# A change to a kernel

A Trainium2 kernel in raw Bass. Each change is traced through the code before it is run; then its result is given, and at the end why.

## The inputs

From the reference program:

~~~python
D_MODEL = 1024
BATCH = 1
SEQ = 512
DEPTH = 1
POOL_WIDTH = D_MODEL // 2
POOL_GROUPS = 4
POOL_GROUP_WIDTH = POOL_WIDTH // POOL_GROUPS
POOL_WINDOWS = (2, 4, 8, 16)
CONV_WIDTH = D_MODEL // 2
CONV_KERNEL = 31
N_BRANCHES = 2
IN_WIDTH = POOL_WIDTH + 2 * CONV_WIDTH + N_BRANCHES * D_MODEL
PEER_HEADS = 8
PEER_KEY_DIM = 256
PEER_HALF_DIM = PEER_KEY_DIM // 2
N_KEYS = 128
N_EXPERTS = N_KEYS * N_KEYS
PEER_TOPK_HALF = 16
PEER_TOPK = 16
PEER_CHUNK = 128
N_MOD = 6
EPS = 1e-6
HEAD_DIM = 64
N_DIFF_HEADS = (D_MODEL // 2) // (2 * HEAD_DIM)
N_DIL_HEADS = (D_MODEL // 2) // HEAD_DIM
DIFF_WIDTH = N_DIFF_HEADS * 2 * HEAD_DIM
DIL_WIDTH = N_DIL_HEADS * HEAD_DIM
MIX_WIDTH = DIFF_WIDTH + DIL_WIDTH
D_FF = 256 * ((8 * D_MODEL // 3 + 255) // 256)
DILATED_CONFIGS = ((128, 1), (512, 4), (2048, 16))
NUM_BUCKETS = 32
MAX_DISTANCE = 2048
N_BIAS_COLS = 2 * N_DIFF_HEADS + N_DIL_HEADS
Q_BLOCK = 128
_drawn_inputs = setup_inputs
def setup_inputs(seed=0):
    out = dict(first_inputs(seed))
    for name, value in second_inputs(seed + 1).items():
        if name != "x":
            out[name + "_2"] = value
    return out
def setup_inputs(seed=0):
    import zlib
    import numpy as np
    out = dict(_drawn_inputs(seed))
    spreads = {}
    factors = {'ada_b': 4.127,
     'norm1_g': 4.018,
     'b_in': 8.0,
     'pool_scale': 5.26,
     'dw_bias': 21.537,
     'conv_ln_g': 13.855,
     'conv_ln_b': 60.373,
     'norm2_g': 10.03,
     'lambda_q1_2': 2.762,
     'lambda_k2_2': 7.878,
     'ffn2_norm_2': 3.183}
    for name, (base, spread) in spreads.items():
        noise = np.random.default_rng([zlib.crc32(name.encode()), seed]).standard_normal(out[name].shape)
        drawn = base * np.exp(spread * noise) if base else spread * noise
        out[name] = __import__('jax').numpy.asarray(drawn.astype(out[name].dtype))
    for name, factor in factors.items():
        out[name] = (out[name] * factor).astype(out[name].dtype)
    return out
~~~

## The kernel

This version passes the check below. Parts that the changes do not touch are left out, as marked.

~~~python
import math
from contextlib import ExitStack
from itertools import cycle
import numpy as np
import concourse.bass as bass
from concourse import mybir
F32 = mybir.dt.float32
F32R = mybir.dt.float32r
U32 = mybir.dt.uint32
ALU = mybir.AluOpType
ACT = mybir.ActivationFunctionType
AX_X = mybir.AxisListType.X
P = 128
S = 512
D = 1024
KT = D // P
# ... lines 17 to 26 left out
EXPERT_TILES = N_KEYS
# ... lines 28 to 30 left out
D_FF = 256 * ((8 * D // 3 + 255) // 256)
FT = D_FF // P
DH = 64
DIFF_HEADS = 4
DIL_HEADS = 8
N_MAPS = 2 * DIFF_HEADS + DIL_HEADS
LAM0 = 0.8 - 0.6 * math.exp(-0.3 * 0)
EPS = 1e-6
NEG = -1.0e30
BIAS_L = 640
# ... lines 41 to 44 left out
UP_PER_HEAD = 5
KEPT_BACK = 68
BIAS_HEAD = 2
BIAS_PARTS = 8
# ... lines 49 to 71 left out
class Lane:
    def __init__(self, engine):
        self.engine, self.seen = engine, {}
    def wait_ge(self, sem, value):
        if value > self.seen.get(sem.name, 0):
            self.seen[sem.name] = value
            self.engine.wait_ge(sem, value)
# ... lines 79 to 82 left out
def program(nc, t, ctx):
    def sb(name, shape, dt=F32, stack=ctx):
        return stack.enter_context(nc.sbuf_tensor(name, shape, dt))
    sm = {}
    def semaphores(names):
        for name in names.split():
            sm[name] = ctx.enter_context(nc.semaphore(name))
    semaphores("cols_in const_in x_in pool_w_in keys_in table_in att_in bias_out chunk_out0 chunk_out1 g_in0 g_in1 g_in2 out_done")
    semaphores(" ".join(f"gelu_kept{i}" for i in range(GELU_SLOTS)))
    semaphores(" ".join(f"gelu_in{i}" for i in range(GELU_SLOTS)))
    semaphores(" ".join(f"row_in{i}" for i in range(ROWS)))
    semaphores(" ".join(f"raw_in{i}" for i in range(RAW_SLOTS)))
# ... lines 95 to 106 stand in the diff
    ones = sb("ones", [P, P])
    iota128 = sb("iota128", [P, P])
    iota16 = sb("iota16", [P, TOPK])
    cols = sb("cols", [P, N_COLS])
    window_fix = sb("window_fix", [P, CT, PAD_POOL])
    mod = sb("mod", [P, 48])
    c_act = sb("c_act", [P, KT])
    gain1 = sb("gain1", [P, KT])
    gain2 = sb("gain2", [P, KT])
    gain_f = sb("gain_f", [P, KT])
    subln = sb("subln", [P, 1])
    eps = sb("eps", [P, 1])
    x = sb("x", [P, KT, S])
    h_hi = sb("h_hi", [P, KT, S], F32R)
    h_lo = sb("h_lo", [P, KT, S], F32R)
    tmp = sb("tmp", [P, 4, S])
    spare = sb("spare", [P, 3 * S])
    sq = spare[:, 0:2 * S].rearrange("p (a s) -> p a s", a=2)
    rstd_2 = spare[:, 2 * S:3 * S]
    buckets = spare[0:DH, 0:2 * BIAS_L].rearrange("p (a x) -> p a x", a=2)
    table = spare[0:DH, 2 * BIAS_L:2 * BIAS_L + N_MAPS]
    rstd = sb("rstd", [P, S])
    sq_sum = sb("sq_sum", [P, S])
# ... lines 130 to 180 left out
    y_all = sb("y_all", [P, DT, D], stack=peer)
    peer.close()
    ffn = ExitStack()
    f_hi = sb("f_hi", [P, FT, S], F32R, stack=ffn)
    f_lo = sb("f_lo", [P, FT, S], F32R, stack=ffn)
# ... lines 186 to 188 left out
    v_nat = sb("v_nat", [P, TT, D], stack=att)
    bias = sb("bias", [P, 4, S], stack=att)
    mult = sb("mult", [P, S], stack=att)
    lam = sb("lam", [P, 8], stack=att)
    stat = sb("stat", [P, 2 * TT * N_MAPS], stack=att)
# ... lines 194 to 199 stand in the diff
    def col(name, k, w=1):
        base, width = COLS[name]
        assert k + w <= width
        return cols[:, base + k:base + k + w]
    def modc(part, k, w=1):
        return mod[:, part * KT + k:part * KT + k + w]
    stream, slab_of = [], {}
    def plan(name, slabs, key=None):
        for n in slabs:
            if key:
                slab_of[key, n] = sum(1 for s in stream if s[1])
            stream.append((t[name][n], key))
# ... lines 212 to 228 left out
    tile_order = list(range(KEPT_BACK, EXPERT_TILES)) + list(range(KEPT_BACK))
# ... lines 230 to 265 left out
    def tensor_program():
# ... lines 267 to 427 left out
        for i, b in enumerate(tile_order):
            if b >= KEPT_BACK and b + 1 < EXPERT_TILES:
# ... lines 430 to 433 left out
            for tt in range(DT):
                for half in range(2):
                    tokens, wide = slice(tt * P, (tt + 1) * P), slice(half * S, (half + 1) * S)
# ... lines 437 to 446 left out
        def swiglu(f, ready):
            for n in range(FT):
                event = FT * f + n + 1
                pair = claim(turn, "ffn_g", event, sm["ffn_g"], event), claim(turn, "ffn_u", event, sm["ffn_u"], event)
                if n == 0:
                    project_both(slab_of[f"gate_up{f}", 0], *pair, h_hi, h_lo, ready)
                else:
                    for half in range(2):
                        project(slab_of[f"gate_up{f}", 2 * n + half], pair[half], h_hi, h_lo, range(KT), ready)
                if n == 0:
                    norm_ones(2 if f == 0 else 5)
                if n == 2 and f == 0:
                    norm_ones(3)
            block, k = 0, slab_of[f"ffn_down{f}", 0]
            for n in range(KT):
                bank = claim(turn, "ffn_down", KT * f + n, sm["x_ffn"], KT * f + n + 1)
                for j in range(FT):
                    pe.wait_ge(*lo_event[k + block // SLAB])
                    pe.wait_ge(sm["f_lo"], FT * f + j + 1)
                    s, cut = (k + block // SLAB) % SPLIT_SLOTS, slice(block % SLAB * P, (block % SLAB + 1) * P)
                    three(bank[:], w_hi[:, s, cut], w_lo[:, s, cut], f_hi[:, j, :], f_lo[:, j, :], j == 0, j == FT - 1)
# ... lines 468 to 470 left out
        def mixed_ready(kt):
            return (sm["h_lo_pool"], kt // 3 + 1) if kt % 3 == 2 else (sm["h_lo"], 3 * KT + kt - kt // 3 + 1)
        for half in range(2):
            four = [claim(turn, "value", half * TT + tt, sm["v_out"], half * TT + tt + 1) for tt in range(TT)]
            for kt in range(KT):
                k = slab_of["value", 16 + half * 4 + kt // 2]
                pe.wait_ge(*lo_event[k])
                pe.wait_ge(*mixed_ready(kt))
                wide = slice(kt % 2 * S, (kt % 2 + 1) * S)
                for tt in range(TT):
                    cut = slice(tt * P, (tt + 1) * P)
                    three(four[tt][:], h_hi[:, kt, cut], h_lo[:, kt, cut], w_hi[:, k % SPLIT_SLOTS, wide], w_lo[:, k % SPLIT_SLOTS, wide],
# ... lines 483 to 494 left out
        def unit_scores(n):
            head, qt = units[n]
            width = (qt + 1) * P
            for mid in maps_of(head):
                qi, ki, off, _ = maps[mid]
                pe.wait_ge(sm["qk_out"], qk_place[qi] + 1)
                pe.wait_ge(sm["qk_out"], qk_place[ki] + 1)
# ... lines 502 to 513 left out
        def head_values(head):
# ... lines 515 to 522 left out
            pe.wait_ge(sm["v_out"], 2 * TT)
# ... lines 524 to 526 left out
        def sub_norms():
            for c in range(DIFF_HEADS):
# ... lines 529 to 531 left out
                te.matmul(bank[:], ones[:], tmp[:, c, :], start=True, stop=True).then_inc(sm["sub_mm"], 1)
# ... lines 533 to 553 left out
        for n in range(KT):
            if n == 0:
                pair = [claim(turn, "out2", i, sm["x_att"], i + 1) for i in range(2)]
                project_both(slab_of["out2", 0], *pair, h_hi, h_lo, o_ready)
            elif n > 1:
                project(slab_of["out2", n], claim(turn, "out2", n, sm["x_att"], n + 1), h_hi, h_lo, range(KT), o_ready)
        swiglu(1, h_ready(3 * KT + 6))
        norm_ones(6)
    def scalar_program():
        se = nc.scalar
        ac = Lane(se)
        next_hi = [0]
        def ahead(u):
            while next_hi[0] < min(u + SPLIT_SLOTS, n_slabs):
                k = next_hi[0]
                next_hi[0] += 1
                i = raw_of[k]
                ac.wait_ge(sm[f"raw_in{i % RAW_SLOTS}"], 16 * (i // RAW_SLOTS + 1))
# ... lines 572 to 584 stand in the diff
                    ac.wait_ge(sm["square_add"], k - 2)
            else:
                before = KT - 1 + (n - 1) * (KT - 2)
                if k > 2:
                    ac.wait_ge(sm["square_add"], before + k - 2)
# ... lines 590 to 599 stand in the diff
        ac.wait_ge(sm["cols_in"], 16)
        se.activation(c_act[:], col("c", 0, 8), ACT.Sigmoid).then_inc(sm["c_sig"], 1)
        se.dma_start(x[:], t["x"]).then_inc(sm["x_in"], 16)
        ac.wait_ge(sm["x_in"], 16)
        for k in range(KT):
            square(0, k)
        ac.wait_ge(sm["pads"], 1)
        norm_root(0, rstd)
        ahead(0)
        ac.wait_ge(sm["mod"], 2)
        for k in range(KT):
            ac.wait_ge(sm["scaled"], k + 1)
            se.activation(h_hi[:, k, :], tmp[:, k % 4, :], ACT.Identity, bias=modc(0, k)).then_inc(sm["h_hi"], 1)
        se.dma_start(pool_w[:], t["pool_w"]).then_inc(sm["pool_w_in"], 16)
        for c in range(CT):
            ahead(slab_of["in", c])
            ac.wait_ge(*done_slab("in", c))
            se.activation(p_pad[:, c, PAD_POOL:], banks_of["p", c][:], ACT.Identity, bias=col("b_in", c)).then_inc(sm["p_out"], 1)
        for c in range(CT):
# ... lines 619 to 622 left out
            se.activation(a_val[:], banks_of["a", c][:], ACT.Identity, bias=col("b_in", CT + c)).then_inc(sm["a_out"], 1)
            ahead(slab_of["in", 5 + 2 * c])
            ac.wait_ge(*done_slab("in", 5 + 2 * c))
            se.activation(tmp[:, c % 2, :], banks_of["sig", c][:], ACT.Sigmoid, bias=col("b_in", 2 * CT + c)).then_inc(sm["sig_out"], 1)
        for n in range(2 * KT):
            ahead(slab_of["in", 12 + n])
            ac.wait_ge(*done_slab("in", 12 + n))
            se.activation(gates[:, n, :], banks_of["gate", n][:], ACT.Sigmoid, bias=col("b_in", 3 * CT + n)).then_inc(sm["gates"], 1)
        for c in range(CT):
            ac.wait_ge(sm["centered"], c + 1)
            if c == 0:
                ac.wait_ge(sm["square_add"], KT - 1)
            if c >= 2:
                ac.wait_ge(sm["conv_sqsum"], c - 1)
            se.activation(sq[:, c % 2, :], conv[:, c, :], ACT.Square).then_inc(sm["conv_sq"], 1)
# ... lines 638 to 643 stand in the diff
            ac.wait_ge(sm["ln_y"], c + 1)
            ac.wait_ge(sm["b_lo"], c + 1)
            se.activation(tmp[:, c, :], conv[:, c, :], ACT.Sigmoid, bias=col("conv_ln_b", c)).then_inc(sm["ln_sig"], 1)
        for c in range(CT):
            ac.wait_ge(sm["ln_out"], c + 1)
            se.copy(b_hi[:, CT + c, :], tmp[:, c, :]).then_inc(sm["b_hi"], 1)
        for n in range(KT):
            ahead(slab_of["merge", n])
            ac.wait_ge(sm["merge_add"], n + 1)
            se.copy(h_hi[:, n, :], tmp[:, n % 2 * 2, :]).then_inc(sm["m_hi"], 1)
        for n in range(KT):
            ahead(slab_of["out", n])
            ac.wait_ge(sm["x_mix"], n + 1)
            square(1, n)
        norm_root(1, rstd)
        se.dma_start(keys[:], t["keys"]).then_inc(sm["keys_in"], 16)
        ac.wait_ge(*done_slab("out", KT - 1))
        for k in range(KT):
            ac.wait_ge(sm["scaled"], KT + k + 1)
            se.activation(h_hi[:, k, :], tmp[:, k % 4, :], ACT.Identity, bias=modc(3, k)).then_inc(sm["h_hi"], 1)
        def gelu_out(b):
            s = b % GELU_SLOTS
            if GELU_SLOTS <= b < KEPT_BACK + GELU_SLOTS:
                ac.wait_ge(sm[f"gelu_kept{s}"], 16 * (b // GELU_SLOTS))
            if b >= KEPT_BACK + GELU_SLOTS:
                ac.wait_ge(sm["act_lo"], b - KEPT_BACK - GELU_SLOTS + 1)
            ac.wait_ge(*done_slab("up", b))
            se.activation(gelu[:, s, :], banks_of["up", b][:, 0:DENSE], ACT.Gelu_apprx_tanh).then_inc(sm["gelu"], 1)
            if b < KEPT_BACK:
                ac.wait_ge(sm["gelu"], b + 1)
                se.dma_start(t["gelu_scratch"][b], gelu[:, s, :]).then_inc(sm[f"gelu_kept{s}"], 16)
        def q_out(n):
            ahead(slab_of["query", n])
            if n >= 4:
# ... lines 678 to 690 stand in the diff
        q_out(1)
        for half in range(2):
            ac.wait_ge(sm["h_mm"], half + 1)
            se.copy(h_tok[:, half * S:(half + 1) * S], banks_of["h_tok", half][:]).then_inc(sm["h_tok"], 1)
        b = 0
        for h in range(HEADS):
            if h + 1 < HEADS:
                q_out(2 * h + 2)
                q_out(2 * h + 3)
            for _ in range(UP_PER_HEAD):
# ... lines 701 to 709 stand in the diff
                for kind in range(2):
                    for width, off in ((S, 0), (BIAS_L - S, S)):
                        n += 1
                        ac.wait_ge(sm["bias_mm"], n)
                        se.mul(by_dist[:, kind * BIAS_L + off:kind * BIAS_L + off + width], banks_of["bias", n - 1][0:DIL_HEADS, 0:width],
                               DH ** 0.5).then_inc(sm["bias_row"], 1)
# ... lines 716 to 720 left out
        se.copy(gate_tok[:], sel_s[:, DT].rearrange("p h k -> p (h k)")).then_inc(sm["gate_tok"], 1)
        for n in range(3):
            ac.wait_ge(sm["sel_mm"], n + 1)
            se.copy(sel_t[:, n, :], banks_of["sel", n][:, 0:DENSE]).then_inc(sm["sel_t"], 1)
# ... lines 725 to 727 left out
        def stage_out(g):
# ... lines 729 to 733 left out
            se.copy(stage_all[:, half, :, o:o + TOK4].rearrange("p b t -> p t b"),
                    banks_of["hot", g][:].rearrange("p (t b) -> p t b", t=TOK4)).then_inc(sm["staged"], 1)
# ... lines 736 to 748 left out
        def act_half(i, s):
            ac.wait_ge(sm["weighed"], i + 1)
            if i >= ACT_SLOTS:
                ac.wait_ge(*done_slab("down", tile_order[i - ACT_SLOTS]))
            se.copy(act_hi[:, i % ACT_SLOTS, :], gelu[:, s, :]).then_inc(sm["act_hi"], 1)
        def gelu_back(i):
            b, s = tile_order[i], gelu_slot(i)
# ... lines 756 to 758 left out
        def act_and_back(i):
            act_half(i, gelu_slot(i))
            after = i + GELU_SLOTS - 1
            if after < EXPERT_TILES and tile_order[after] < KEPT_BACK:
                gelu_back(after)
        chunks_out(ac)
        gelu_out(KEPT_BACK)
        for i, b in enumerate(tile_order):
            up_next = b >= KEPT_BACK and b + 1 < EXPERT_TILES
            if up_next:
                ahead(slab_of["up", b + 1])
            for n in act_at[i]:
                act_and_back(n)
            ahead(slab_of["down", b])
            if up_next:
                gelu_out(b + 1)
# ... lines 775 to 814 stand in the diff
                ac.wait_ge(sm["x_ffn"], KT * f + n + 1)
                square(4 if f == 0 else 6, n)
        swiglu(0)
        norm_root(4, rstd)
        ac.wait_ge(*done_slab("gate_up0", 43))
        for k in range(KT):
            ac.wait_ge(sm["scaled"], 2 * KT + k + 1)
            se.copy(h_hi[:, k, :], tmp[:, k % 4, :]).then_inc(sm["h_hi"], 1)
        ac.wait_ge(sm["lam"], 2)
        se.activation(lam[:, 2:4], lam[:, 0:2], ACT.Exp).then_inc(sm["lam_exp"], 1)
        for half in range(2):
            for k in range(4):
                ahead(slab_of["value", 16 + 4 * half + k])
            ac.wait_ge(*done_slab("value", 16 + 4 * half + 3))
            for tt in range(TT):
                se.copy(v_nat[:, tt, half * S:(half + 1) * S], banks_of["value", half * TT + tt][:]).then_inc(sm["v_out"], 1)
        n_blocks, qk_order = 0, [n for pair in QK_PAIRS for n in pair]
        turned, subs, given = [], iter(range(20)), 0
        def head_out(head):
            if head < DIFF_HEADS:
                ac.wait_ge(sm["value_mm"], head + 1)
                se.copy(qk_t[:, head, :], banks_of["o", head][:]).then_inc(sm["o_out"], 1)
            elif (head - DIFF_HEADS) % 2:
                pair = (head - DIFF_HEADS) // 2
                ac.wait_ge(sm["value_mm"], head + 1)
                se.copy(qk_t[:, 8 + pair, :], banks_of["o", DIFF_HEADS + pair][:]).then_inc(sm["o_out"], 1)
        def sub_step(i):
            if i < 2 * DIFF_HEADS and i % 2 == 0:
                c = i // 2
                ac.wait_ge(sm["o_out"], c + 1)
                se.activation(tmp[:, c, :], qk_t[:, c, :], ACT.Square).then_inc(sm["sub_sq"], 1)
            if i == 2 * DIFF_HEADS:
                ac.wait_ge(sm["sub_var"], DIFF_HEADS)
                se.activation(qk_t[:, DIFF_HEADS:2 * DIFF_HEADS, :], qk_t[:, DIFF_HEADS:2 * DIFF_HEADS, :], ACT.Sqrt).then_inc(sm["sub_root"], 1)
        def o_half(i):
# ... lines 850 to 857 left out
            se.copy(h_hi[:, c, :], src).then_inc(sm["o_hi"], 1)
        for n in range(len(units) + UNITS_AHEAD):
            if n >= UNITS_AHEAD:
# ... lines 861 to 867 left out
                se.copy(prob_t[:, head % 2, 0:qt + 1, qt * P:(qt + 1) * P],
                        banks_of["turn", m][:, 0:(qt + 1) * P].rearrange("p (k q) -> p k q", q=P)).then_inc(sm["turned"], 1)
# ... lines 870 to 907 left out
    def vector_program():
        ve = nc.vector
        v = Lane(ve)
        next_raw, n_ada_done = [0], [0]
        def ada_step(i):
            part, k = divmod(n_ada_done[0], KT)
# ... lines 914 to 917 left out
            if k == 0:
                if part > 1:
                    v.wait_ge(sm["ada_sum"], part - 1)
                ve.tensor_scalar(acc, w, c, None, ALU.mult).then_inc(sm["ada_step"], 1)
            else:
                v.wait_ge(sm["ada_step"], KT * part + k)
# ... lines 924 to 939 left out
        def modulate(part):
            v.wait_ge(sm["ada_sum"], part + 1)
            ve.tensor_tensor(mod[:, part * KT:(part + 1) * KT], banks_of["ada", part][:, 0:KT], col("ada_b", part * KT, KT),
                             ALU.add).then_inc(sm["mod"], 1)
        def invert(n, out):
            v.wait_ge(sm["norm_root"], n + 1)
            ve.reciprocal(out[:], out[:]).then_inc(sm["norm_inv"], 1)
        def last_square(n):
            v.wait_ge(sm["square"], KT * (n + 1))
            v.wait_ge(sm["square_add"], KT - 1 + (KT - 2) * n)
            ve.tensor_tensor(sq_sum[:], sq_sum[:], sq[:, (KT - 1) % 2, :], ALU.add).then_inc(sm["square_last"], 1)
        def normed(j, gain, shift, pool_part):
            def scale(k):
                if k >= 4:
                    v.wait_ge(sm["h_lo"], h_lo_before[j] + rest_of(k - 4))
                    if pool_part:
                        v.wait_ge(sm["h_lo_pool"], len([i for i in range(k - 3) if i % 3 == 2]))
                ve.scalar_tensor_tensor(tmp[:, k % 4, :], x[:, k, :], gain(k), rstd[:], ALU.mult, ALU.mult).then_inc(sm["scaled"], 1)
            rest_of = lambda k: len([i for i in range(k + 1) if not (pool_part and i % 3 == 2)])
            scale(0)
            for k in range(KT):
                if k + 1 < KT:
                    scale(k + 1)
                if pool_part and k % 3 == 2:
                    continue
                v.wait_ge(sm["h_hi"], h_hi_before[j] + k + 1)
                if shift is None:
                    ve.tensor_tensor(h_lo[:, k, :], tmp[:, k % 4, :], h_hi[:, k, :].bitcast(F32), ALU.subtract).then_inc(sm["h_lo"], 1)
# ... lines 968 to 973 stand in the diff
        modulate(0)
        ada_only(14)
        invert(0, rstd)
        ada_only(16)
# ... lines 978 to 980 left out
        ve.scalar_tensor_tensor(gain1[:], modc(1, 0, KT), 1.0, col("norm1_g", 0, KT), ALU.add, ALU.mult).then_inc(sm["gains"], 1)
        v.wait_ge(sm["gains"], 1)
        v.wait_ge(sm["norm_inv"], 1)
        v.wait_ge(sm["x_in"], 16)
        normed(0, lambda k: gain1[:, k:k + 1], lambda k: modc(0, k), False)
        def taps():
            for pair in ((0, 1), (2, 3)):
                for j in range(CONV_K):
                    for c in pair:
                        tap, src, acc = col("dw_kernel", c * CONV_K + j), glu[:, c, j:j + S], conv[:, c, :]
                        if j == 0:
                            v.wait_ge(sm["glu"], c + 1)
                            v.wait_ge(sm["pads"], 3)
                            ve.tensor_scalar(acc, src, tap, col("dw_bias", c), ALU.mult, ALU.add).then_inc(sm[f"tap{c}"], 1)
# ... lines 995 to 1001 left out
        for c in range(CT):
            for half in range(2):
                ahead(slab_of["in", 4 + 2 * c + half])
                if half:
                    v.wait_ge(sm["sig_out"], c + 1)
                    ve.tensor_tensor(glu[:, c, PAD_CONV:], a_val[:], tmp[:, c % 2, :], ALU.mult).then_inc(sm["glu"], 1)
# ... lines 1008 to 1021 left out
        for c in range(CT):
            ve.scalar_tensor_tensor(conv[:, c, :], banks_of["conv_sum", 0][:], -1.0 / CW, conv[:, c, :], ALU.mult, ALU.add).then_inc(
                sm["centered"], 1)
        def pool_rest(c):
            v.wait_ge(sm["b_hi"], c + 1)
            ve.tensor_tensor(b_lo[:, c, :], tmp[:, c, :], b_hi[:, c, :].bitcast(F32), ALU.subtract).then_inc(sm["b_lo"], 1)
        for c in range(CT):
            v.wait_ge(sm["pool_mm"], c + 1)
            ve.tensor_scalar(tmp[:, c, :], banks_of["pool", c][:], col("pool_scale", c), None, ALU.mult).then_inc(sm["pool_scaled"], 1)
# ... lines 1031 to 1034 left out
        ve.reciprocal(rstd[:], rstd[:]).then_inc(sm["conv_inv"], 1)
# ... lines 1036 to 1151 left out
        ve.tensor_tensor(values, e_, soft[:].unsqueeze(2).to_broadcast([P, TT * HEADS, TOPK]), ALU.mult).then_inc(sm["gated"], 1)
# ... lines 1153 to 1165 left out
        def weigh(i):
            s, n = gelu_slot(i), i // G_TILES
            src = gelu[:, s, :].rearrange("p (c t) -> p c t", t=CHUNK)
            if tile_order[i] >= KEPT_BACK:
                v.wait_ge(sm["gelu"], tile_order[i] + 1)
            else:
                v.wait_ge(sm[f"gelu_in{s}"], 16 * (tile_order[i] // GELU_SLOTS + 1))
# ... lines 1173 to 1178 left out
        def row(e):
            kind, h, j = row_order[e]
            s, n = rows[:, e % ROWS, :], h * TOPK + j
            v.wait_ge(sm[f"row_in{e % ROWS}"], 16 * (e // ROWS + 1))
            if kind == "u":
                v.wait_ge(sm["h_tok"], 3)
                ve.tensor_tensor_reduce(out=s, in0=s, in1=h_tok[:], scale=1.0, scalar=0.0, op0=ALU.mult, op1=ALU.add,
# ... lines 1186 to 1189 left out
                v.wait_ge(sm["gate_tok"], 1)
                ve.tensor_tensor(dots[:, n:n + TOPK], dots[:, n:n + TOPK], gate_tok[:, n:n + TOPK], ALU.mult).then_inc(sm["dot_weight"], 1)
                v.wait_ge(sm["dot_weight"], h + 1)
            if n == 0:
                ve.tensor_scalar(y_tok[:], s, dots[:, 0:1], None, ALU.mult).then_inc(sm["row_used"], 1)
# ... lines 1195 to 1200 stand in the diff
            ahead(slab_of["up", b])
        chunks_out(v)
        for i, b in enumerate(tile_order):
            for n in act_at[i]:
                weigh(n)
            if b >= KEPT_BACK and b + 1 < EXPERT_TILES:
# ... lines 1207 to 1216 left out
        for tt in range(DT):
            v.wait_ge(sm["blocks"], end_of[slab_of["down", tile_order[-1]]] - 2 * (DT - tt) + 2)
            ve.tensor_copy(y_all[:, tt, S:D], banks_of["y", 2 * tt + 1][:]).then_inc(sm["y_dve"], 1)
        v.wait_ge(sm["gain_f"], 1)
        v.wait_ge(sm["mod"], 6)
        def scaled_rest(j, dt, gain):
            v.wait_ge(sm["h_hi"], h_hi_before[j] + dt + 1)
            ve.scalar_tensor_tensor(h_lo[:, dt, :], x[:, dt, :], gain, h_hi[:, dt, :].bitcast(F32), ALU.mult, ALU.subtract).then_inc(sm["h_lo"], 1)
        for dt in range(KT):
            v.wait_ge(sm["y_turn"], dt + 1)
            ve.scalar_tensor_tensor(x[:, dt, :], banks_of["y_turn", dt][:], modc(5, dt), x[:, dt, :], ALU.mult, ALU.add).then_inc(sm["x_peer"], 1)
# ... lines 1228 to 1230 left out
        scaled_rest(2, KT - 1, gain_f[:, KT - 1:KT])
        def norm_in_place(name):
            for k in range(KT):
                ve.scalar_tensor_tensor(x[:, k, :], x[:, k, :], col(name, k), rstd[:], ALU.mult, ALU.mult).then_inc(
                    sm["x_norm" if name == "final_g" else "x_out"], 1)
# ... lines 1236 to 1242 stand in the diff
                ve.tensor_tensor(s, banks_of["ffn_g", event][:], scale[:], ALU.mult).then_inc(sm["ffn_g"], 1)
                v.wait_ge(*done_slab(f"gate_up{f}", 2 * n + 1))
                ve.tensor_tensor(s2, banks_of["ffn_u", event][:], scale[:], ALU.mult).then_inc(sm["ffn_u"], 1)
                v.wait_ge(sm["ffn_silu"], event)
                v.wait_ge(sm["ffn_u"], event)
# ... lines 1248 to 1275 stand in the diff
                ve.scalar_tensor_tensor(x[:, n, :], banks_of["ffn_down", KT * f + n][:], 0.5, x[:, n, :], ALU.mult, ALU.add).then_inc(sm["x_ffn"], 1)
            last_square(4 if f == 0 else 6)
        swiglu(0)
        invert(4, rstd)
        v.wait_ge(sm["norm_inv"], 5)
        normed(3, lambda k: col("mix_norm_2", k), None, True)
        v.wait_ge(sm["att_in"], 32)
        ve.tensor_tensor(lam_in[:, 0:2, :], lam_in[:, 0:2, :], lam_in[:, 2:4, :], ALU.mult).then_inc(sm["lam"], 1)
        v.wait_ge(sm["lam"], 1)
        ve.tensor_reduce(lam[:, 0:2], lam_in[:, 0:2, :], AX_X, ALU.add).then_inc(sm["lam"], 1)
        v.wait_ge(sm["lam_exp"], 1)
        ve.tensor_tensor(lam[:, 4:5], lam[:, 2:3], lam[:, 3:4], ALU.subtract).then_inc(sm["lam"], 1)
        v.wait_ge(sm["lam"], 3)
        ve.tensor_scalar(lam[:, 5:6], lam[:, 4:5], LAM0, None, ALU.add).then_inc(sm["lam"], 1)
        ve.tensor_scalar(subln[:], col("subln_gain_2", 0), 1.0 - LAM0, None, ALU.mult).then_inc(sm["lam"], 1)
        v.wait_ge(sm["lam"], 5)
        for k in range(8):
            ahead(slab_of["value", 16 + k])
        def unit_bias(n):
# ... lines 1295 to 1298 left out
            for mid in maps_of(head):
                e, bc, k = map_place(n, mid), maps[mid][3], 2 * (mid * TT + qt)
                out = probs[:, n % UNITS_AHEAD, mid % 2 if mid < 2 * DIFF_HEADS else 0, 0:width]
                v.wait_ge(sm["score_mm"], e + 1)
                v.wait_ge(sm[f"bias_in{bc % 4}"], 16 * (bc // 4 + 1))
                ve.tensor_tensor_reduce(out=out, in0=banks_of["score", e][:, 0:width], in1=bias[:, bc % 4, S - width:S], scale=DH ** -0.5,
                                        scalar=-3.0e38, op0=ALU.add, op1=ALU.max, accum_out=stat[:, k:k + 1]).then_inc(sm["biased"], 1)
                v.wait_ge(sm["biased"], e + 1)
                ve.tensor_scalar(stat[:, k:k + 1], stat[:, k:k + 1], -1.0, None, ALU.mult).then_inc(sm["neg_max"], 1)
        n_weigh = [0]
        def unit_weights(n):
# ... lines 1310 to 1314 left out
            for m, mid in enumerate(mids):
                v.wait_ge(sm["prob"], map_place(n, mid) + 1)
                if mid >= 2 * DIFF_HEADS:
                    ve.tensor_tensor_reduce(out=w[m], in0=w[m], in1=mult[:, S - width:S], scale=1.0, scalar=0.0, op0=ALU.mult,
                                            op1=ALU.add, accum_out=sums[m]).then_inc(sm["lam"], 1)
                    n_weigh[0] += 1
                    v.wait_ge(sm["lam"], 5 + n_weigh[0])
                ve.reciprocal(sums[m], sums[m]).then_inc(sm["lam"], 1)
                n_weigh[0] += 1
            v.wait_ge(sm["lam"], 5 + n_weigh[0])
            if head < DIFF_HEADS:
                ve.tensor_tensor(sums[1], sums[1], lam[:, 5:6], ALU.mult).then_inc(sm["lam"], 1)
                ve.tensor_scalar(w[0], w[0], sums[0], None, ALU.mult).then_inc(sm["lam"], 1)
                n_weigh[0] += 2
                v.wait_ge(sm["lam"], 5 + n_weigh[0])
# ... lines 1330 to 1372 left out
    def pool_program():
        ge = nc.gpsimd
        po = Lane(ge)
        next_lo = [k for k in range(n_slabs) if k in on_pool]
        def ahead(u):
            while next_lo and next_lo[0] < u + SPLIT_SLOTS:
                k = next_lo.pop(0)
                po.wait_ge(sm["w_hi"], k + 1)
                ge.tensor_tensor(w_lo[:, k % SPLIT_SLOTS, :], raw[:, raw_of[k] % RAW_SLOTS, :], w_hi[:, k % SPLIT_SLOTS, :].bitcast(F32),
                                 ALU.subtract).then_inc(sm["w_lo_pool"], 1)
        def add_squares(n):
            before = 0 if n == 0 else KT - 1 + (KT - 2) * (n - 1)
            for k in range(1, KT if n == 0 else KT - 1):
                po.wait_ge(sm["square"], KT * n + k + 1)
                po.wait_ge(sm["square_add"], before + k - 1)
                ge.tensor_tensor(sq_sum[:], sq_sum[:], sq[:, k % 2, :], ALU.add).then_inc(sm["square_add"], 1)
        ge.memset(eps[:], EPS).then_inc(sm["pads"], 1)
        add_squares(0)
        ge.memset(p_pad[:, :, 0:PAD_POOL], 0.0).then_inc(sm["pads"], 1)
        ge.memset(glu[:, :, 0:PAD_CONV], 0.0).then_inc(sm["pads"], 1)
        n_window = 0
        po.wait_ge(sm["pads"], 2)
        for c, w in enumerate(POOL_WINDOWS):
            po.wait_ge(sm["p_out"], c + 1)
            src, shift, lv, lo_col = p_pad[:, c, :], 1, 0, 0
            while shift < w:
                lo_col += shift
                dst = pooled[:, lv % 2, :]
                po.wait_ge(sm["window"], n_window)
                ge.tensor_tensor(dst[:, lo_col:], src[:, lo_col:], src[:, lo_col - shift:PAD_POOL + S - shift], ALU.add).then_inc(sm["window"], 1)
# ... lines 1403 to 1405 left out
            po.wait_ge(sm["window"], n_window)
            ge.tensor_scalar(body, src[:, PAD_POOL:], 1.0 / w, None, ALU.mult).then_inc(sm["window"], 1)
            po.wait_ge(sm["const_in"], 80)
            po.wait_ge(sm["window"], n_window + 1)
            ge.tensor_tensor(body[:, 0:PAD_POOL], body[:, 0:PAD_POOL], window_fix[:, c, :], ALU.mult).then_inc(sm["window"], 1)
            n_window += 2
            po.wait_ge(sm["window"], n_window)
            ge.tensor_tensor(body, body, p_pad[:, c, PAD_POOL:], ALU.subtract).then_inc(sm["mixed"], 1)
        for n in range(KT):
            po.wait_ge(sm["merge_p"], n + 1)
            po.wait_ge(sm["merge_c"], n + 1)
            ge.tensor_tensor(tmp[:, n % 2 * 2, :], tmp[:, n % 2 * 2, :], tmp[:, n % 2 * 2 + 1, :], ALU.add).then_inc(sm["merge_add"], 1)
        add_squares(1)
        rows_expert = {"u": t["expert_u_rows"], "v": t["expert_v"].rearrange("b p d -> (b p) d")}
        def gather(e):
            kind, h, j = row_order[e]
            n = h * TOPK + j
            po.wait_ge(sm["route"], ROUTE_OPS * (h + 1))
            if e >= ROWS:
                po.wait_ge(sm["row_used"], e - ROWS + 1)
            ge.indirect_dma_start(rows[:, e % ROWS, :], None, rows_expert[kind], bass.IndirectOffsetOnAxis(row_idx[:, n:n + 1], 0)).then_inc(
                sm[f"row_in{e % ROWS}"], 16)
        b = 0
        for h in range(HEADS):
            if h + 1 < HEADS:
                ahead(slab_of["query", 2 * h + 2])
                ahead(slab_of["query", 2 * h + 3])
# ... lines 1433 to 1438 stand in the diff
        add_squares(3)
        add_squares(4)
        ge_bias = [0]
        def load_bias(m):
            skew = bass.AP(b_dram.tensor, m * BIAS_L + P - 1, [[N_MAPS * BIAS_L - 1, P], [1, S]])
# ... lines 1444 to 1451 stand in the diff
        given = 0
        for n in range(len(units) + UNITS_AHEAD):
            if n >= O_FROM and given < len(O_ORDER) - 1:
                c = O_ORDER[given]
                given += 1
                po.wait_ge(sm["o_hi"], given)
                src = qk_t[:, c, :] if c < DIFF_HEADS else qk_t[:, 4 + c, :]
                ge.tensor_tensor(h_lo[:, c, :], src, h_hi[:, c, :].bitcast(F32), ALU.subtract).then_inc(sm["o_lo_pool"], 1)
            if n < len(units) and units[n][1] == TT - 1:
                for mid in maps_of(units[n][0]):
                    m = maps[mid][3] + 4
                    if m < N_MAPS:
                        po.wait_ge(sm["biased"], map_place(n, mid) + 1)
# ... lines 1465 to 1467 left out
    def sync_program():
        sp = Lane(nc.sync)
        def load(i):
            if i >= RAW_SLOTS:
                sp.wait_ge(*raw_free[i - RAW_SLOTS])
            nc.sync.dma_start(raw[:, i % RAW_SLOTS, :], stream[i][0]).then_inc(sm[f"raw_in{i % RAW_SLOTS}"], 16)
        def load_g(n):
            if n >= G_SLOTS:
                sp.wait_ge(sm["weighed"], G_TILES * (n - G_SLOTS + 1))
            b0 = tile_order[n * G_TILES]
            nc.sync.dma_start(g_tile[:, n % G_SLOTS].rearrange("p c b t -> p c (b t)"),
                              g_dram[:, :, b0:b0 + G_TILES, :].rearrange("c p b t -> p c (b t)")).then_inc(sm[f"g_in{n % G_SLOTS}"], 16)
        first_down = raw_of[slab_of["down", tile_order[0]]]
        for i in range(len(stream)):
            load(i)
            key = stream[i][1]
            if i == raw_of[slab_of["query", 2 * BIAS_HEAD]]:
                sp.wait_ge(sm["norm_sum"], 2)
                nc.sync.dma_start(table, t["rel_bias"]).then_inc(sm["table_in"], 16)
                nc.sync.dma_start(buckets, t["buckets"]).then_inc(sm["table_in"], 16)
            if i == first_down:
                chunks_out(sp)
                for n in range(G_SLOTS):
                    load_g(n)
            if key == "down":
# ... lines 1493 to 1502 stand in the diff
        sp.wait_ge(sm["out_done"], 16 * KT)
        chunks_out(sp)
        sp.wait_ge(sm["bias_out"], b_out_done)
    row_order = [("u", 0, j) for j in range(TOPK)]
    for h in range(HEADS):
        if h + 1 < HEADS:
            row_order += [("u", h + 1, j) for j in range(TOPK)]
        row_order += [("v", h, j) for j in range(TOPK)]
# ... lines 1511 to 1517 stand in the diff
    assert e == 2 * SLOTS
    gelu_of_head_after = {}
    for h in range(HEADS):
        at = [i for i in range(EXPERT_TILES) if row_number["u", h, TOPK - 1] in rows_at[i]][0]
        gelu_of_head_after.setdefault(at + 1, []).append(h)
    def gelu_slot(i):
        return tile_order[i] % GELU_SLOTS
    first_kept = EXPERT_TILES - KEPT_BACK
    act_at = [[i] if i < first_kept - 1 else [i, i + 1] if i == first_kept - 1 else [i + 1] if i + 1 < EXPERT_TILES else []
              for i in range(EXPERT_TILES)]
    down_at = {raw_of[slab_of["down", b]]: i for i, b in enumerate(tile_order)}
    h_hi_before = [0, KT, 2 * KT, 3 * KT, 4 * KT]
    h_lo_before = [0, KT, None, 3 * KT]
    units = [(head, qt) for head in range(DIFF_HEADS + DIL_HEADS) for qt in range(TT)]
    maps = [(c, 4 + c, DH * m, 2 * c + m) for c in range(DIFF_HEADS) for m in range(2)]
    maps += [(8 + h // 2, 12 + h // 2, DH * (h % 2), 8 + h) for h in range(DIL_HEADS)]
# ... lines 1534 to 1551 left out
    banks_of = {}
    def ffn_place_free(lane, f):
        if f == 0:
            lane.wait_ge(sm["x_peer"], KT)
        else:
            lane.wait_ge(*done_slab("out2", KT - 1))
    def attention_place_free(lane):
        lane.wait_ge(*done_down(0, KT - 1))
# ... lines 1560 to 1589 left out
    for kind in range(2):
# ... lines 1591 to 1602 left out
def laid_out(a):
# ... lines 1604 to 1631 left out
    lam = np.stack([a["lambda_q1_2"][0], a["lambda_q2_2"][0], a["lambda_k1_2"][0], a["lambda_k2_2"][0]])
# ... lines 1633 to 1652 left out
~~~

## The check

Each version is built for the chip and then run in the instruction-level simulator with its race detector on. The run must end, and the outputs must be finite and agree with the reference within bounds. A version can fail by a data race, a semaphore race, a deadlock, NaN or inf, wrong values, a read of memory that it has not written, or a refusal by the build. The simulator fills memory that was never written with NaN and refuses most reads of bytes that still belong to an earlier tile.

## Change 1, to the kernel above

~~~diff
--- before.py
+++ after.py
@@ -95,12 +95,12 @@
     semaphores("bias_in0 bias_in1 bias_in2 bias_in3")
     semaphores("w_hi w_lo_dve w_lo_pool blocks")
     semaphores("c_sig c_act ada_step ada_sum mod gains")
-    semaphores("square square_add square_last norm_sum norm_root norm_inv scaled h_hi h_lo h_lo_pool")
+    semaphores("square square_add square_last norm_sum norm_root norm_inv scaled h_hi h_lo h_lo_pool both_g")
     semaphores("pads p_out window mixed a_out sig_out glu tap0 tap1 tap2 tap3 conv_sum centered conv_sq conv_sqsum conv_root "
                "conv_inv pool_mm pool_scaled b_hi b_lo ln_y ln_sig ln_out gates merge_p merge_c merge_add m_hi m_lo x_mix")
     semaphores("q_out h_mm h_tok scores route soft_e soft gated sel_mm sel_t gate_tok hot_dve hot_mm staged")
     semaphores("gelu weighed act_hi act_lo row_used dot_gelu dot_weight y_zero y_act y_dve y_turn bias_mm bias_row x_peer gain_f")
-    semaphores("ffn_g ffn_silu ffn_u ffn_m f_hi f_lo x_ffn x_norm inv_2 v_out qk_out lam lam_exp score_mm biased neg_max prob "
+    semaphores("ffn_g ffn_silu ffn_u ffn_m f_hi f_lo x_ffn x_norm v_out qk_out lam lam_exp score_mm biased neg_max prob "
                "mapped turn_mm turned value_mm o_out sub_sq sub_mm sub_var sub_root sub_inv sub_out o_hi o_lo o_lo_pool x_att x_out")
     banks = [ctx.enter_context(nc.psum_tensor(f"bank{i}", [P, S], F32)) for i in range(8)]
     ident = sb("ident", [P, P])
@@ -194,6 +194,7 @@
     probs = sb("probs", [P, UNITS_AHEAD, 2, S], stack=att)
     prob_t = sb("prob_t", [P, 2, TT, S], stack=att)
     att.close()
+    both_g, eps_2 = gain1, gain2[:, 0:1]
     by_dist = tmp[0:DIL_HEADS].rearrange("p a s -> p (a s)")
     lam_in = rstd_2[:, 0:4 * DH].rearrange("p (a d) -> p a d", a=4)
     g_dram, b_dram = t["g_scratch"], t["bias_scratch"]
@@ -572,13 +573,13 @@
                 if k >= SPLIT_SLOTS:
                     ac.wait_ge(sm["blocks"], end_of[k - SPLIT_SLOTS])
                 se.copy(w_hi[:, k % SPLIT_SLOTS, :], raw[:, i % RAW_SLOTS, :]).then_inc(sm["w_hi"], 1)
-        def square(n, k):
+        def square(n, k, scale=1.0):
             if k == 0:
                 ac.wait_ge(sm["norm_sum"], n)
-                se.activation(sq_sum[:], x[:, 0, :], ACT.Square).then_inc(sm["square"], 1)
+                se.activation(sq_sum[:], x[:, 0, :], ACT.Square, scale=scale).then_inc(sm["square"], 1)
             else:
                 ring(n, k)
-                se.activation(sq[:, k % 2, :], x[:, k, :], ACT.Square).then_inc(sm["square"], 1)
+                se.activation(sq[:, k % 2, :], x[:, k, :], ACT.Square, scale=scale).then_inc(sm["square"], 1)
         def ring(n, k):
             if n == 0:
                 if k > 2:
@@ -590,10 +591,10 @@
                 else:
                     ac.wait_ge(sm["square_add"], before)
                     ac.wait_ge(sm["square_last"], n - 1)
-        def norm_root(n, out):
+        def norm_root(n, out, bias=eps):
             se.preload_act_table(ACT.Sqrt)
             ac.wait_ge(sm["norm_sum"], n + 1)
-            se.activation(out[:], banks_of["norm", n][:], ACT.Sqrt, scale=1.0 / D, bias=eps[:]).then_inc(sm["norm_root"], 1)
+            se.activation(out[:], banks_of["norm", n][:], ACT.Sqrt, scale=1.0 / D, bias=bias[:, 0:1]).then_inc(sm["norm_root"], 1)
         se.dma_start(cols[:], t["cols"]).then_inc(sm["cols_in"], 16)
         for dst, name in ((ones, "ones"), (ident, "ident"), (window_fix, "window_fix"), (iota128, "iota128"), (iota16, "iota16")):
             se.dma_start(dst[:], t[name]).then_inc(sm["const_in"], 16)
@@ -638,6 +639,7 @@
         for c in range(CT):
             ac.wait_ge(sm["pool_scaled"], c + 1)
             se.copy(b_hi[:, c, :], tmp[:, c, :]).then_inc(sm["b_hi"], 1)
+        se.preload_act_table(ACT.Sqrt)
         ac.wait_ge(sm["conv_sqsum"], CT)
         se.activation(rstd[:], banks_of["conv_sq", 0][:], ACT.Sqrt, scale=1.0 / CW, bias=eps[:]).then_inc(sm["conv_root"], 1)
         for c in range(CT):
@@ -678,13 +680,6 @@
                 ac.wait_ge(sm["scores"], 2 * (n // 2 - 1))
             ac.wait_ge(*done_slab("query", n))
             se.copy(q_t[:, n // 2 % 2, n % 2, :], banks_of["query", n][:]).then_inc(sm["q_out"], 1)
-        def bias_rows(part):
-            kind, q = divmod(part, BIAS_PARTS)
-            some = slice(q * P // BIAS_PARTS, (q + 1) * P // BIAS_PARTS)
-            ac.wait_ge(sm["bias_row"], 4)
-            se.dma_start(b_dram[some, kind * 8:kind * 8 + 8, :].rearrange("q m x -> m q x"),
-                         by_dist[:, kind * BIAS_L:(kind + 1) * BIAS_L].unsqueeze(1).to_broadcast([DIL_HEADS, P // BIAS_PARTS, BIAS_L])).then_inc(
-                             sm["bias_out"], 16)
         ac.wait_ge(sm["const_in"], 80)
         se.copy(ident_r[:], ident[:]).then_inc(sm["h_tok"], 1)
         q_out(0)
@@ -701,9 +696,6 @@
                 ahead(slab_of["up", b])
                 gelu_out(b)
                 b += 1
-                part = b - 1 - UP_PER_HEAD * (BIAS_HEAD + 1)
-                if 0 <= part < 2 * BIAS_PARTS:
-                    bias_rows(part)
             if h == BIAS_HEAD:
                 ac.wait_ge(sm["h_lo"], 2 * KT)
                 n = 0
@@ -775,40 +767,34 @@
             for h in gelu_of_head_after.get(i, []):
                 ac.wait_ge(sm["row_used"], row_number["u", h, TOPK - 1] + 1)
                 se.activation(dots[:, h * TOPK:(h + 1) * TOPK], dots[:, h * TOPK:(h + 1) * TOPK], ACT.Gelu_apprx_tanh).then_inc(sm["dot_gelu"], 1)
+        ac.wait_ge(sm["both_g"], 2)
+        se.activation(both_g[:], both_g[:], ACT.Sqrt, bias=eps[:]).then_inc(sm["both_g"], 1)
         for tt in range(DT):
             ac.wait_ge(sm["blocks"], end_of[slab_of["down", tile_order[-1]]] - 2 * (DT - tt) + 1)
             se.copy(y_all[:, tt, 0:S], banks_of["y", 2 * tt][:]).then_inc(sm["y_act"], 1)
         ac.wait_ge(sm["gain_f"], 1)
+        ac.wait_ge(sm["both_g"], 3)
         for dt in range(KT):
             ac.wait_ge(sm["x_peer"], dt + 1)
-            square(2, dt)
+            square(2, dt, both_g[:, dt:dt + 1])
             se.activation(h_hi[:, dt, :], x[:, dt, :], ACT.Copy, scale=gain_f[:, dt:dt + 1]).then_inc(sm["h_hi"], 1)
         def swiglu(f):
-            waiting = []
             for n in range(FT):
                 ahead(slab_of[f"gate_up{f}", 2 * n])
                 ahead(slab_of[f"gate_up{f}", 2 * n + 1])
-                if f == 0 and n == 0:
-                    norm_root(2, rstd)
+                if n == 0:
+                    norm_root(2 if f == 0 else 5, rstd, eps_2 if f == 0 else eps)
+                if f == 0 and n == 1:
                     for k in range(KT):
-                        ac.wait_ge(sm["x_norm"], k + 1)
                         square(3, k)
-                if f == 0 and n == 2:
                     norm_root(3, rstd_2)
-                if f == 1 and n == 0:
-                    norm_root(5, rstd)
-                waiting.append(n)
-                if f == 0 and n < 2:
-                    continue
-                for m in waiting:
-                    event = FT * f + m + 1
-                    ac.wait_ge(sm["ffn_g"], event)
-                    se.activation(tmp[:, m % 2 * 2, :], tmp[:, m % 2 * 2, :], ACT.Silu).then_inc(sm["ffn_silu"], 1)
-                    if m == 0:
-                        ffn_place_free(ac, f)
-                    ac.wait_ge(sm["ffn_m"], event)
-                    se.copy(f_hi[:, m, :], tmp[:, m % 2 * 2, :]).then_inc(sm["f_hi"], 1)
-                waiting.clear()
+                event = FT * f + n + 1
+                ac.wait_ge(sm["ffn_g"], event)
+                se.activation(tmp[:, n % 2 * 2, :], tmp[:, n % 2 * 2, :], ACT.Silu).then_inc(sm["ffn_silu"], 1)
+                if n == 0:
+                    ffn_place_free(ac, f)
+                ac.wait_ge(sm["ffn_m"], event)
+                se.copy(f_hi[:, n, :], tmp[:, n % 2 * 2, :]).then_inc(sm["f_hi"], 1)
             k = slab_of[f"ffn_down{f}", 0]
             for n in range(KT):
                 ahead(k + FT * (n + 1) // SLAB - 1)
@@ -968,6 +954,7 @@
                 else:
                     ve.scalar_tensor_tensor(h_lo[:, k, :], tmp[:, k % 4, :], shift(k), h_hi[:, k, :].bitcast(F32), ALU.add,
                                             ALU.subtract).then_inc(sm["h_lo"], 1)
+        v.wait_ge(sm["cols_in"], 16)
         v.wait_ge(sm["c_sig"], 1)
         ve.tensor_tensor(c_act[:], c_act[:], col("c", 0, 8), ALU.mult).then_inc(sm["c_act"], 1)
         ada_only(8)
@@ -1195,6 +1182,8 @@
             else:
                 v.wait_ge(sm["row_used"], e)
                 ve.scalar_tensor_tensor(y_tok[:], s, dots[:, n:n + 1], y_tok[:], ALU.mult, ALU.add).then_inc(sm["row_used"], 1)
+        ve.tensor_tensor(both_g[:], col("final_g", 0, KT), col("final_g", 0, KT), ALU.mult).then_inc(sm["both_g"], 1)
+        ve.memset(eps_2, EPS * EPS).then_inc(sm["both_g"], 1)
         ve.tensor_tensor(gain_f[:], col("final_g", 0, KT), col("ffn1_norm_2", 0, KT), ALU.mult).then_inc(sm["gain_f"], 1)
         while_up = list(range(UP_PER_HEAD * HEADS + GROUPS4 // GROUPS_PER_TILE + 1, KEPT_BACK + 1))
         for b in while_up:
@@ -1236,7 +1225,7 @@
         def swiglu(f):
             def both(n):
                 event, i = FT * f + n + 1, n % 2 * 2
-                s, s2, scale = tmp[:, i, :], tmp[:, i + 1, :], (rstd_2, rstd)[f]
+                s, s2, scale = tmp[:, i, :], tmp[:, i + 1, :], rstd
                 v.wait_ge(*done_slab(f"gate_up{f}", 2 * n))
                 if n >= 2:
                     v.wait_ge(sm["f_lo"], event - 2)
@@ -1248,28 +1237,23 @@
                 ve.tensor_tensor(s, s, s2, ALU.mult).then_inc(sm["ffn_m"], 1)
                 v.wait_ge(sm["f_hi"], event)
                 ve.tensor_tensor(f_lo[:, n, :], s, f_hi[:, n, :].bitcast(F32), ALU.subtract).then_inc(sm["f_lo"], 1)
-            waiting = []
             for n in range(FT):
                 ahead(slab_of[f"gate_up{f}", 2 * n])
                 ahead(slab_of[f"gate_up{f}", 2 * n + 1])
-                if f == 0 and n == 0:
-                    invert(2, rstd)
-                    v.wait_ge(sm["norm_inv"], 3)
-                    norm_in_place("final_g")
+                if n == 0:
+                    invert(2 if f == 0 else 5, rstd)
+                    v.wait_ge(sm["norm_inv"], 3 if f == 0 else 6)
+                both(n)
+                if f == 0 and n == 1:
                     last_square(3)
                 if f == 0 and n == 2:
                     invert(3, rstd_2)
                     v.wait_ge(sm["norm_inv"], 4)
-                    ve.tensor_tensor(rstd_2[:], rstd_2[:], rstd[:], ALU.mult).then_inc(sm["inv_2"], 1)
-                    v.wait_ge(sm["inv_2"], 1)
-                if f == 1 and n == 0:
-                    invert(5, rstd)
-                    v.wait_ge(sm["norm_inv"], 6)
-                waiting.append(n)
-                if f == 1 or n >= 2:
-                    for m in waiting:
-                        both(m)
-                    waiting.clear()
+                if f == 0 and 3 <= n < 3 + KT // 2:
+                    for k in (2 * (n - 3), 2 * (n - 3) + 1):
+                        ve.scalar_tensor_tensor(x[:, k, :], x[:, k, :], col("final_g", k), rstd_2[:], ALU.mult, ALU.mult).then_inc(sm["x_norm"], 1)
+            if f == 0:
+                v.wait_ge(sm["x_norm"], KT)
             for n in range(KT):
                 ahead(slab_of[f"ffn_down{f}", 0] + FT * (n + 1) // SLAB - 1)
                 v.wait_ge(*done_down(f, n))
@@ -1433,6 +1417,13 @@
             for _ in range(UP_PER_HEAD):
                 ahead(slab_of["up", b])
                 b += 1
+        po.wait_ge(sm["bias_row"], 4)
+        for part in range(2 * BIAS_PARTS):
+            kind, q = divmod(part, BIAS_PARTS)
+            some = slice(q * P // BIAS_PARTS, (q + 1) * P // BIAS_PARTS)
+            ge.dma_start(b_dram[some, kind * 8:kind * 8 + 8, :].rearrange("q m x -> m q x"),
+                         by_dist[:, kind * BIAS_L:(kind + 1) * BIAS_L].unsqueeze(1).to_broadcast([DIL_HEADS, P // BIAS_PARTS, BIAS_L])).then_inc(
+                             sm["bias_out"], 16)
         for e in range(2 * SLOTS):
             gather(e)
         add_squares(2)
@@ -1444,8 +1435,10 @@
             ge.dma_start(bias[:, m % 4, :], skew).then_inc(sm[f"bias_in{m % 4}"], 16)
         po.wait_ge(sm["bias_out"], b_out_done)
         attention_place_free(po)
+        ge.dma_start(lam_in, t["lam_in"]).then_inc(sm["att_in"], 16)
         for m in range(4):
             load_bias(m)
+        ge.dma_start(mult[:], t["mult"]).then_inc(sm["att_in"], 16)
         for i, k in enumerate((2, 5)):
             po.wait_ge(sm["h_hi"], h_hi_before[2 + 1] + k + 1)
             ge.tensor_tensor(h_lo[:, k, :], tmp[:, k % 4, :], h_hi[:, k, :].bitcast(F32), ALU.subtract).then_inc(sm["h_lo_pool"], 1)
@@ -1493,10 +1486,6 @@
                 at = down_at[i]
                 if at % G_TILES == G_TILES - 1 and G_SLOTS <= at // G_TILES + 1 < EXPERT_TILES // G_TILES:
                     load_g(at // G_TILES + 1)
-            if key == "value" and stream[i - 1][1] != "value":
-                attention_place_free(sp)
-                nc.sync.dma_start(mult[:], t["mult"]).then_inc(sm["att_in"], 16)
-                nc.sync.dma_start(lam_in, t["lam_in"]).then_inc(sm["att_in"], 16)
         for k in range(KT):
             sp.wait_ge(sm["x_out"], k + 1)
             nc.sync.dma_start(t["out"][:, k, :], x[:, k, :]).then_inc(sm["out_done"], 16)
@@ -1511,7 +1500,7 @@
     row_number = {r: e for e, r in enumerate(row_order)}
     rows_at, e, due = [], 0, 0.0
     for i in range(EXPERT_TILES):
-        due += 3.2 if tile_order[i] >= KEPT_BACK and i >= 1 else 1.1
+        due += 3.0 if tile_order[i] >= KEPT_BACK and i >= 1 else 1.2
         n = min(int(due), 2 * SLOTS)
         rows_at.append(list(range(e, n)))
         e = n
~~~

### Trace

1. The hunks in order.
 - Semaphores: `both_g` is added, `inv_2` is dropped.
 - Aliases: `both_g` is all of `gain1` [P, 8]; `eps_2` is `gain2[:, 0:1]`.
 - ACT `square` gets a scale; `norm_root` gets a bias operand.
 - ACT gets a `Sqrt` preload before the conv root.
 - `bias_rows` (16 DMAs from `by_dist` in `tmp`, semaphore `bias_out`) leaves ACT with its call.
 - ACT takes the root of `both_g`, scales `square(2, dt)` by it, and has a reordered `swiglu` (norms 2, 3, 5; `rstd`, `rstd_2`; `tmp`, `f_hi`).
 - Vector: an added wait on `cols_in`; a product and a memset on `both_g`; `scale` is always `rstd`; `swiglu` is reordered, with `x_norm` at n = 3..6.
 - Pool: issues the 16 bias DMAs before the gathers, and the `lam_in` and `mult` DMAs. Sync loses those two.
 - The row pace becomes 3.0 and 1.2.

2. Names and first writes. `both_g` is written by `ve.tensor_tensor(both_g[:], col("final_g", 0, KT), ...)` and `eps_2` by `ve.memset(eps_2, EPS * EPS)`, each adding 1. ACT waits `sm["both_g"], 2`, takes the root in place, and waits for 3 before using it as a scale. ACT's own increment cannot supply the 2, since it is issued after that wait. The `eps` bias was covered by ACT's earlier wait on `pads`. The printed read of `gain1` is in `normed(0, ...)`, far earlier on Vector. `bias[:, 0:1]` is [P, 1] for `eps` and for `eps_2`. This place closes.

3. Is the arithmetic still that of two stacked norms? With r1 = 1/sqrt(m + e), m = mean(x²), and y = x·g·r1, the combined factor is r1/sqrt(r1²·mean(g²x²) + e) = 1/sqrt(mean(g²x²) + e·m + e²) = 1/sqrt(mean((g² + e)x²) + e²). `both_g` = sqrt(g² + e) and bias e² give exactly that in `rstd`. Norm 3 is the plain mean of x², and its `rstd_2` serves `x_norm`. Using `rstd` as `scale` is right, so the values agree.

4. The row pace. SLOTS is 128, so 256 rows are needed. i = 0 gives 1.2, i = 1..59 gives 177, and i = 60..127 gives 81.6; the sum is 259.8, and `min(int(due), 2 * SLOTS)` reaches 256. The last "u" row is number 223, taken when `due` reaches 224: 178.2 + 1.2m gives m = 39, tile 98, so its Gelu sits at tile 99. The rows of `("v", 7, j)` start at 240, later than that. `assert e == 2 * SLOTS` holds.

5. The moved bias DMAs. Pool waits `sm["bias_row"], 4`, supplied by the four `se.mul` at h = 2 on ACT. Pool reaches this wait after its query and up splits, and ACT does not need a gather to reach h = 2. Does a later writer of `tmp` wait for `bias_out`? The printed `both` has no such wait, and lines 1154 to 1165, 1207 to 1216 and 1228 to 1230 are left out. That place stays undecided. `bias_out` still counts 16 DMAs.

6. `lam_in` lies over `rstd_2`. Pool first runs `add_squares(4)`, which needs ACT's `square(4, n)`, which waits for `x_ffn`. Vector gives `x_ffn` only after `v.wait_ge(sm["x_norm"], KT)`, so the last reads of `rstd_2` are finished. Vector waits `sm["att_in"], 32`, the full total of both DMAs, before reading `lam_in`. Pool issues both before its `h_lo_pool` work, so `normed(3, ...)` makes no cycle with them. Closed.

7. ACT's new `swiglu(0)`, n = 0. `norm_root(2, rstd, eps_2)` waits for `norm_sum` ≥ 3, then ACT waits for `ffn_g` ≥ 1, issues Silu (`ffn_silu` = 1), waits for `ffn_m` ≥ 1 and writes `f_hi`. Vector, n = 0: `invert(2, rstd)`, then `both(0)` gives `ffn_g` and `ffn_u`, waits `ffn_silu` ≥ 1, gives `ffn_m`, waits `f_hi` ≥ 1 and gives `f_lo`. Tensor runs `norm_ones(2)` at its own n = 0, after `project_both`. The first trip completes.

8. ACT, n = 1, in program order:
 - `if f == 0 and n == 1:` eight calls `square(3, k)`, taking `square` to 32;
 - in the same branch `norm_root(3, rstd_2)`, with `ac.wait_ge(sm["norm_sum"], n + 1)`, that is `norm_sum` ≥ 4;
 - only then `ac.wait_ge(sm["ffn_g"], event)` and the Silu that takes `ffn_silu` from 1 to 2.
 The old code placed `norm_root(3, rstd_2)` at n == 2 and held the Silus of tiles 0 and 1 back in `waiting`.

9. Vector, n = 1, in program order:
 - `both(n)` comes first: `ffn_g` = 2, `ffn_u` = 2, then `v.wait_ge(sm["ffn_silu"], event)` with event = 2;
 - after `both` returns, `last_square(3)` waits `square` ≥ 32 and adds the last `sq` slice to `sq_sum`, giving the fourth `square_last`.
 The old code ran `last_square(3)` at n = 0 with no `both` before it.

10. Can `norm_sum` reach 4 without that `last_square(3)`? Tensor calls `norm_ones(2 if f == 0 else 5)` at n = 0 and `norm_ones(3)` at n = 2, the fourth of the series 0, 1, 2, 3. The body of `norm_ones` is left out. Its operand must be the finished `sq_sum`, which `last_square` completes, and `square(n, 0)` relies on `norm_sum` ≥ n to overwrite `sq_sum`. A matmul issued before the last add would leave out slice 7 and would race with the Vector write. Norm 0 to norm 2 work through the same function, each needing its `last_square`, so `norm_ones(3)` waits for `square_last` 4.

11. The circle follows. ACT at n = 1 waits for `norm_sum` 4. Tensor's `norm_ones(3)` waits for `last_square(3)`. Vector stands in `both(1)` on `ffn_silu` 2. The Silu that would give 2 lies behind ACT's wait. Is there another source of `ffn_silu`? The printed code has one increment, the Silu in ACT's `swiglu`, once per n, and it gave 1 at n = 0. Could the queue let the Silu go first? The Trainium skill states that ScalarE and VectorE queues are strict FIFO, and these waits stand in each engine's own program order. Pool cannot break the circle either: its `add_squares(3)` covers k = 1..6 only (`range(1, KT ... else KT - 1)`), and slice 7 is Vector's.

12. The rest of the new Vector body, were it reached. `invert(3, rstd_2)` at n = 2 and x_norm pairs (0,1), (2,3), (4,5), (6,7) at n = 3..6 cover all eight slices. ACT's `square(3, k)` reads of `x` lie before `norm_root(3)`, which `invert(3)` waits for, so the in-place writes are ordered.

13. Ranking. The circle at n = 1 of `swiglu(0)` depends on no timing and is met on every schedule. The open question on `tmp` against the bias DMAs rests on unseen lines and is only possible. The forecast is that ACT, Vector and Tensor stop for ever in the second step of the first SwiGLU, with Pool and Sync held up behind them.

Verdict before the run: it deadlocks (chance of passing: 4 in 100).

### Result

The version deadlocked.

~~~text
DeadlockException: Deadlock detected!
simulate(): machine quiescent with 13 timeline(s) still parked — deadlock:
  Core 0: ACT waits for PE, PE waits for DVE, DVE waits for ACT.
  Core 0: ACT is stuck at I-15366 (Activation, kernel.py:597): norm_sum (Sem151) is 3 and must be >= 4. PE I-8529 (Matmult, kernel.py:310) would add 1, but PE is stuck at it; 3 more instructions would add to it.
  Core 0: PE is stuck at I-8529 (Matmult, kernel.py:310): square_last (Sem150) is 2 and must be >= 3. DVE I-20376 (TensorTensor, kernel.py:936) would add 1, but comes 4 instructions after I-20370, where DVE is stuck; 3 more instructions would add to it.
  Core 0: DVE is stuck at I-20370 (EventSemaphore, just before kernel.py:1237): ffn_silu (Sem220) is 1 and must be >= 2. ACT I-15368 (Activation, kernel.py:793) would add 1, but comes 2 instructions after I-15366, where ACT is stuck; 42 more instructions would add to it.
  Core 0: PL is stuck at I-23227 (EventSemaphore, just before kernel.py:1372): square (Sem148) is 32 a
~~~

## Trying a fix

Steps 8 to 11 found this circle: ACT lacks norm_sum 4, PE lacks square_last 3 (the third add, not step 10's fourth), DVE lacks ffn_silu 2. The repair must issue `last_square(3)` before `both(1)` blocks; swapping them keeps ACT's order. The Pool line is cut.

~~~diff
--- before.py
+++ after.py
@@ -1244,7 +1244,7 @@
                     invert(2 if f == 0 else 5, rstd)
                     v.wait_ge(sm["norm_inv"], 3 if f == 0 else 6)
-                both(n)
                 if f == 0 and n == 1:
                     last_square(3)
+                both(n)
                 if f == 0 and n == 2:
                     invert(3, rstd_2)
~~~

`last_square(3)` needs only `square` 32, which the message shows reached, and `square_add` 25 from Pool, neither behind the second Silu. PE already stands at the norm matmul, so `norm_sum` 4, `norm_root(3, rstd_2)` and the Silu follow. The swap changes no count and no space. The remaining risk is a second fault in the unexecuted part: the overlay of `lam_in` on `rstd_2`, the moved DMAs, or the final values. Chance of passing: 86 in 100.

The patched version passed the check.

The pass confirms that moving the last add ahead of `both(1)` breaks the ring, and with it the whole version's values and order in the simulator; it was not run on a chip. The patch cures the fault and keeps the change's parts. It gives up an overlap: the products of tile 1 now wait for the squares of norm 3. The try says that the repair must move `last_square(3)` ahead of `both(1)`, but another order would also break the ring. ACT's `norm_root(3, rstd_2)` could stand behind tile 1's copy into `f_hi`. Behind the Silu alone would not do, because `both(1)` also waits for `f_hi` 2 before Vector reaches `last_square(3)`. This other order is untried.

## Why change 1 failed

The rule comes from the code and the message: a wait never ends when every increment that could satisfy it lies behind that same wait, directly or through the waits of other engines. The old order was protected because Vector ran `last_square(3)` at n = 0 before any `both`, and both engines held tiles 0 and 1 in `waiting`. A chip would hang too: the Trainium skill's page "Debugging Trainium Hangs" names an unsatisfiable set of semaphore waits as a cause of hangs.

The trace in hindsight. The forecast was right. Step 11 decided it, built on 8 to 10.

False:
- Step 9, "giving the fourth `square_last`": it is the third. Norm 0 is finished by Pool (`range(1, KT if n == 0 else KT - 1)`), so only later norms use `last_square`.
- Step 10, "Norm 0 to norm 2 work through the same function, each needing its `last_square`": norm 0 needs none. So "waits for `square_last` 4" should be 3.

Step 10 inferred the left-out body of `norm_ones`; the message confirms the wait on `square_last`. Step 5's doubt about `tmp` against the bias DMAs rested on left-out lines; the patched version leaves those DMAs as the change put them, and it passed in the simulator.

To carry over. When engines hand work to each other, as in a loop over tiles with a norm interleaved, list each engine's program order and check that no wait needs an increment placed after a wait on the waiting engine's own later output. Take the semaphore counts from who really increments them, including a first trip done by another engine.
